# A change to a kernel

A Trainium2 kernel in raw Bass. Each change is traced through the code before it is run; then its result is given, and at the end why.

## The inputs

From the reference program:

~~~python
D_MODEL = 1024
BATCH = 1
SEQ = 2048
DEPTH = 1
MEM_LEN = 256
EPS = 1e-6
D_MIX = D_MODEL
RET_W = D_MIX // 4
RET_HEADS = 4
RET_HEAD_DIM = RET_W // RET_HEADS
RET_CHUNK = 128
ROPE_BASE = 10000.0
SSD_W = D_MIX // 2
SSD_HEAD_DIM = 64
SSD_HEADS = SSD_W // SSD_HEAD_DIM
SSD_GROUPS = 2
SSD_STATE = 128
SSD_CONV = 4
SSD_CHUNK = 128
SSD_XBC_W = SSD_W + 2 * SSD_GROUPS * SSD_STATE
S5_W = D_MIX - RET_W - SSD_W
S5_GROUP = 16
S5_GROUPS = S5_W // S5_GROUP
S5_STATE = 64
IN_SIZES = (RET_W, RET_W, RET_W, RET_W, SSD_W, SSD_XBC_W, SSD_HEADS, S5_W)
IN_COLS = RET_W * 4 + SSD_W + SSD_XBC_W + SSD_HEADS + S5_W
CROSS_HEADS = 4
CROSS_HEAD_DIM = D_MODEL // CROSS_HEADS
MOE_GROUPS = 4
EXPERTS_PER_GROUP = 8
N_EXPERTS = MOE_GROUPS * EXPERTS_PER_GROUP
TOP_K_INNER = 2
D_EXPERT = D_MODEL // 2
MOE_BLOCK = 128
kernel_name = "hybrid_ret_ssd_s5_hmoe"
F32 = jnp.float32
~~~

The reference program's inputs, by name, type and shape:

~~~text
x: float32 [1, 2048, 1024]
mem: float32 [1, 256, 1024]
norm_mix_g: float32 [1, 1024]
w_in: float32 [1, 1024, 2824]
ret_gn_g: float32 [1, 256]
ssd_conv_w: float32 [1, 4, 1024]
ssd_conv_b: float32 [1, 1024]
ssd_dt_bias: float32 [1, 8]
ssd_A_log: float32 [1, 8]
ssd_D: float32 [1, 8]
ssd_norm_g: float32 [1, 512]
s5_A_re: float32 [1, 16, 64]
s5_A_im: float32 [1, 16, 64]
s5_B_re: float32 [1, 16, 64, 16]
s5_B_im: float32 [1, 16, 64, 16]
s5_C_re: float32 [1, 16, 16, 64]
s5_C_im: float32 [1, 16, 16, 64]
s5_log_step: float32 [1, 16]
s5_D: float32 [1, 256]
s5_w_glu: float32 [1, 256, 256]
s5_b_glu: float32 [1, 256]
w_out: float32 [1, 1024, 1024]
norm_cross_g: float32 [1, 1024]
mem_norm_g: float32 [1024]
w_cq: float32 [1, 1024, 1024]
w_ck: float32 [1, 1024, 1024]
w_cv: float32 [1, 1024, 1024]
w_co: float32 [1, 1024, 1024]
norm_ffn_g: float32 [1, 1024]
w_route_group: float32 [1, 1024, 4]
b_route_group: float32 [1, 4]
w_route_expert: float32 [1, 1024, 32]
b_route_expert: float32 [1, 32]
w_gate: float32 [1, 32, 1024, 512]
w_up: float32 [1, 32, 1024, 512]
w_down: float32 [1, 32, 512, 1024]
norm_final_g: float32 [1024]
~~~

## The kernel

This version passes the check below. Parts that the changes do not touch are left out, as marked.

~~~python
from contextlib import ExitStack
import concourse.bass as bass
from concourse import mybir
import numpy as np
F32 = mybir.dt.float32
F16 = mybir.dt.float16
I32 = mybir.dt.int32
U32 = mybir.dt.uint32
ALU = mybir.AluOpType
ACT = mybir.ActivationFunctionType
AX = mybir.AxisListType
P = 128
D = 1024
KT = D // P
# ... lines 15 to 19 left out
EPS = 1e-6
RH, RD = 4, 64
# ... lines 22 to 29 left out
MEM = 256
NE, NGR, EPG, DE = 32, 4, 8, 512
NB = 2 * T // P + NE
USED_MIN = 2 * T // P
W_SCALE, N_SCALE = 2.0 ** 9, 2.0 ** 5
UNSCALE = 1.0 / (W_SCALE * N_SCALE)
K_ID, K_LE, K_GT, K_ONE, K_LT, K_IOTA = 0, 128, 256, 384, 512, 640
K_TOK = K_IOTA + P
K_GAM = K_TOK + NCH
K_HALF = K_GAM + 2 * RD
# ... lines 40 to 68 left out
def halves(t):
    a, b = list(t[:, :, :].shape)[1:]
    v = t[:, :, :].bitcast(F16).rearrange("p a b -> p (a b)").rearrange("p (h a b) -> p h a b", h=2, a=a)
    return v[:, 0], v[:, 1]
def products(pe, o, a, b, start=True, stop=True):
    n = len(a[0])
    for k in range(n):
        for j, (x, y) in enumerate(((0, 0), (0, 1), (1, 0))):
            ins = pe.matmul(o, a[x][k], b[y][k], start=start and k == 0 and j == 0, stop=stop and k == n - 1 and j == 2)
    return ins
class Chain:
    def __init__(self, eng, sem, turn=0, per=0):
        self.eng, self.sem, self.turn, self.per, self.n = eng, sem, turn, per, 0
# ... lines 82 to 87 left out
def mixer_projections(nc, env, dram):
# ... lines 89 to 92 left out
    with ExitStack() as ctx:
        def sb(name, shape, dt=F32):
            return ctx.enter_context(nc.sbuf_tensor(name, shape, dt))
        held = []
        def sem(name):
            held.append(nc.alloc_semaphore(name))
            return held[-1]
        wi = sb("wi", [P, 2, KT, COLS], F16)
        cst = sb("cst_a", [P, K_IOTA])
        gam = sb("gam", [P, 2 * RD])
        nhalf = sb("nhalf", [P, 64])
# ... lines 104 to 112 left out
        ss = sb("ss_a", [P, GC])
        ms = sb("ms_a", [P, GC])
# ... lines 115 to 118 left out
        junk = hnT[:, 6:8, :].rearrange("p a b -> p (a b)")
# ... lines 120 to 131 left out
        Y = sb("Y", [P, GC, RW + SW])
        HC, ROOMS = COLS // 2, 4
        stage = [t[:, :, :].rearrange("p a b -> p (a b)")[:, h * HC:(h + 1) * HC] for t in (Y, xc) for h in range(2)]
        pieces = [(kt, slice(h * HC, (h + 1) * HC), (2 * kt + h) % ROOMS, (2 * kt + h) // ROOMS) for kt in range(KT) for h in range(2)]
# ... lines 136 to 140 left out
        AB = E[:, :, :].rearrange("p (a h) l -> p a (h l)", a=2)
# ... lines 142 to 150 left out
        bank = [ctx.enter_context(nc.psum_tensor(f"bankA{i}", [P, 512], F32)) for i in range(8)]
        ident, le, gt, ones = (cst[:, k:k + P] for k in (K_ID, K_LE, K_GT, K_ONE))
        dt_, dtA = dts[:, 6, :, :], dts[:, 7, :, :]
        w_ld = [sem(f"w_in_loaded{i}") for i in range(ROOMS)]
        w_hi, w_lo, hn_lo = sem("w_in_nearest"), sem("w_in_rest"), sem("hn_rest")
# ... lines 156 to 158 left out
        big, taken, qk_done, qk_free = sem("big_done"), sem("big_taken"), sem("qk_done"), sem("rope_done")
# ... lines 160 to 170 left out
        ctx.enter_context(nc.allow_non_contiguous_dma(reason="gains by rows, loaded once"))
        block = ctx.enter_context(nc.Block())
# ... lines 173 to 215 left out
        def _(pool):
            pool.memset(S_r[:, :, :], 0.0).then_inc(s_set, 1)
            pool.memset(S_m[:, :, :], 0.0).then_inc(s_set, 1)
            pool.memset(hist[:, :, :], 0.0).then_inc(s_set, 1)
            pool.memset(qz[:, :, :, :], 0.0).then_inc(s_set, 1)
            pool.wait_ge(c_ld, 16 * 14)
            with pool.Fori(0, NG) as g:
                pool.wait_ge(ms_done, g + 1)
                pool.tensor_tensor(rstd[:, :], ms[:, :], nhalf[:, 0:GC], ALU.pow).then_inc(rs_done, 1)
                pool.wait_ge(mo_done, g * 2 + 2)
                pool.tensor_tensor(rso[:, :], mso[:, :], nhalf[:, 0:5 * GC], ALU.pow).then_inc(ro_done, 1)
# ... lines 227 to 439 left out
                def slot(n):
                    pe.wait_ge(taken, g * BIG + max(0, n - 3))
                    if 4 <= n < KT + 4:
                        pe.wait_ge(hn_lo, g * KT + n - 3)
                    return bank[n % 4]
# ... lines 445 to 539 left out
    return held
SBL = 8
SBN = T // SBL
# ... lines 543 to 549 stand in the diff
            return ctx.enter_context(nc.sbuf_tensor(name, shape, dt))
        def sem(name):
            return nc.alloc_semaphore(name)
        cst = sb("cst_b", [P, P])
# ... lines 554 to 569 left out
        U = sb("U5", [P, 2, SBL, S5W])
        Y5 = sb("Y5", [P, 2, SBL, S5W])
        big = sb("s5_big", [P, 8 * 1024])
# ... lines 573 to 586 left out
        Tm = sb("Tm", [P, GQ, LK])
# ... lines 588 to 594 stand in the diff
        zeroed, uc_ready, mb_ready, z_ready, y_taken = (sem("s5_zeroed"), sem("s5_u_sorted"), sem("s5_matrices"),
# ... lines 596 to 599 left out
        pre, gelu, gt_done, gt_taken, glu_done, glu_b, sig, s5_out, st = (
# ... lines 601 to 609 stand in the diff
                for r, a in enumerate(("s5_C_re", "s5_C_im")):
                    sp.dma_start(cnat[:, r, :, j, :], dram[a][0].rearrange("(a g) c p -> (g c) a p", a=2)).then_inc(ld, 16)
                for r, a in enumerate(("s5_B_re", "s5_B_im")):
                    sp.dma_start(bnat[j * S5P:(j + 1) * S5P, r, :, :], dram[a][0].rearrange("g p c -> p g c")).then_inc(ld, 16)
            sp.dma_start(step[:, :], dram["s5_log_step"][0].partition_broadcast(P)).then_inc(ld, 16)
            sp.dma_start(cst[:, :], dram["cst"][:, K_ID:K_ID + P]).then_inc(ld, 16)
# ... lines 616 to 623 stand in the diff
            for h in range(2):
                sp.wait_ge(s5_out, 4 * h + 4)
                sp.dma_start(dram["cat"].rearrange("(h b t) d -> h b t d", h=2, t=SBL)[h, :, :, RW + SW:], Y5[:, h, :, :]).then_inc(st, 16)
# ... lines 627 to 629 left out
        def _(pool):
            for h in held:
                pool.sem_clear(h)
# ... lines 633 to 638 stand in the diff
# ... lines 639 to 737 left out
            while n < SBN:
                b_r, b_i = (bc(t[:, :, n], 2, n) for t in (TC, TS))
                x, y = (tmp[i][:, :, 0:n] for i in range(2))
# ... lines 741 to 746 stand in the diff
            dve.wait_ge(u_ld, 32)
            with dve.Fori(0, S5G // GQ) as q:
# ... lines 749 to 751 left out
                for h in range(2):
                    src = U[:, h, :, bass.ds(q * GQ * S5C, GQ * S5C)].rearrange("p s (g c) -> p g s c", g=GQ)
# ... lines 754 to 790 left out
            for h in range(2):
                hh = slice(h * SBL, (h + 1) * SBL)
# ... lines 793 to 803 left out
            k = slice(2 * SBL - 2, 2 * SBL)
            dve.wait_ge(sig, SBL)
# ... lines 806 to 811 stand in the diff
            for r, C in enumerate((Cr, Ci)):
                act.activation(C[:, :, :].rearrange("p g c -> p (g c)"), bank[1][:, r * 256:(r + 1) * 256], ACT.Copy).then_inc(act0, 1)
            act.wait_ge(s1, env["s5_marks"][0])
            act.activation(r8[:, :], w[:, 1, :], ACT.Exp, scale=float(SBL)).then_inc(s2, 1)
            act.wait_ge(s2, 2)
            act.activation(w[:, 1, :], w[:, 1, :], ACT.Exp).then_inc(s2, 1)
# ... lines 818 to 823 stand in the diff
                    act.activation(UT[:, :, h * P:(h + 1) * P], bank[h][:, :].rearrange("p (g b) -> p g b", g=GQ), ACT.Copy).then_inc(ut_taken, 1)
# ... lines 825 to 834 left out
            for h in range(2):
                hh = slice(h * SBL, (h + 1) * SBL)
# ... lines 837 to 849 left out
        def _(pe):
            pe.wait_ge(ld, 16 * 17)
            for r in range(2):
                ins = pe.transpose(bank[0][:, r * S5G:(r + 1) * S5G], anat[:, r, :, :].rearrange("g a p -> g (a p)"), ident[0:S5G, 0:S5G])
            ins.then_inc(tr0, 1)
            for r in range(2):
# ... lines 856 to 861 stand in the diff
# ... lines 862 to 897 left out
            for j in range(SBL + 1):
# ... lines 899 to 906 left out
                if j:
# ... lines 908 to 911 left out
                    for a in range(2):
# ... lines 913 to 1019 stand in the diff
        nhalf = sb("nhalf_c", [P, GC])
        gc_, gf = sb("g_cross", [P, KT]), sb("g_ffn", [P, KT])
        X = sb("Xc", [P, GC, D])
# ... lines 1023 to 1033 stand in the diff
        qd, q_taken = sem("q_done"), sem("q_taken")
        sc, p_exp, p_max, p_ready = sem("scores_done"), sem("scores_exp"), sem("scores_max"), sem("probs_ready")
        pt, pt_taken = sem("probsT_done"), sem("probsT_taken")
        od, o_taken = sem("o_done"), sem("o_taken")
# ... lines 1038 to 1043 stand in the diff
        @block.sync
        def _(sp):
            xv, cv, hv, nv = (dram[k].rearrange("(g c p) d -> g p c d", c=GC, p=P) if k != "x" else
# ... lines 1047 to 1050 left out
            sp.dma_start(gc_[:, :], dram["norm_cross_g"][0].rearrange("(k p) -> p k", p=P)).then_inc(ld, 16)
            sp.dma_start(gf[:, :], dram["norm_ffn_g"][0].rearrange("(k p) -> p k", p=P)).then_inc(ld, 16)
            sp.dma_start(wr[:, :, 0:NGR], dram["w_route_group"][0].rearrange("(k p) n -> p k n", p=P)).then_inc(ld, 16)
# ... lines 1054 to 1064 stand in the diff
                sp.dma_start(hv[bass.ds(g, 1)].squeeze(0), H[:, :, :]).then_inc(h_st, 16)
# ... lines 1066 to 1074 left out
            sp.wait_ge(h_st, 16 * NG)
# ... lines 1076 to 1081 stand in the diff
                        pool.wait_ge(msd, g * 2 * GC + i * GC + c + 1)
                        pool.tensor_tensor(rs[:, i, c:c + 1], ms[:, i, c:c + 1], nhalf[:, 0:1], ALU.pow).then_inc(rsd, 1)
# ... lines 1084 to 1096 stand in the diff
                            act.wait_ge(pt, g * 2 * GC)
                        act.wait_ge(sq, g * 2 * GC + i * GC + c)
                        act.activation(Pm[:, 0, :, :].rearrange("p h m -> p (h m)"), H[:, c, :], ACT.Square, accum_out=ss[:, i, c:c + 1]).then_inc(sq, 1)
                    for kt in range(KT):
                        act.wait_ge(tr, g * 3 * KT + (i + 1) * KT + kt + 1)
                        act.activation(A[:, kt, :], bank[n % 4][:, :], ACT.Copy, scale=gain[:, kt:kt + 1]).then_inc(tr_taken, 1)
                        n += 1
# ... lines 1104 to 1111 stand in the diff
                            act.wait_ge(pt, g * 2 * GC + 2 * c + j + 1)
                            act.activation(A1[:, 4 * j:4 * j + 4, c * P:(c + 1) * P], bank[6 + j][:, :].rearrange("p (a b) -> p a b", a=4), ACT.Copy).then_inc(pt_taken, 1)
# ... lines 1114 to 1123 left out
                            take_pt(c - 1)
# ... lines 1125 to 1135 stand in the diff
                    for c in range(GC):
# ... lines 1137 to 1143 stand in the diff
                def scale(i, c):
                    dve.wait_ge(sq, g * 2 * GC + i * GC + c + 1)
                    dve.tensor_scalar(ms[:, i, c:c + 1], ss[:, i, c:c + 1], 1.0 / D, EPS, ALU.mult, ALU.add).then_inc(msd, 1)
                    dve.wait_ge(rsd, g * 2 * GC + i * GC + c + 1)
                    dve.tensor_scalar(X[:, c, :], H[:, c, :], rs[:, i, c:c + 1], None, ALU.mult).then_inc(xs, 1)
# ... lines 1149 to 1154 stand in the diff
                    ch.wait()
                    dve.tensor_tensor(Pm[:, c % 2, :, :], Pm[:, c % 2, :, :], bc(rc[:, c, :], 2, MEM), ALU.mult).then_inc(p_ready, 1)
                for c in range(GC):
                    for j in range(2):
                        dve.wait_ge(sc, g * 2 * GC + 2 * c + j + 1)
                        hh = slice(2 * j, 2 * j + 2)
                        ch.post(dve.tensor_reduce(mx[:, c, hh], bank[4 + j][:, :].rearrange("p (a b) -> p a b", a=2), AX.X, ALU.max))
                        ch.wait()
                        dve.tensor_scalar(nm[:, c, hh], mx[:, c, hh], -CD ** -0.5, None, ALU.mult).then_inc(p_max, 1)
# ... lines 1164 to 1169 stand in the diff
                dve.tensor_tensor(o, bank[6][:, 0:GC * (NGR + NE)].rearrange("p (c n) -> p c n", c=GC), bc(br[:, :], 1, GC), ALU.add).then_inc(rt_taken, 1)
                assert ch.n == DVE_TURN, ch.n
        @block.tensor
        def _(pe):
            pe.wait_ge(ld, 16 * 8)
            with pe.Fori(0, NG) as g:
                def transposes(i, n0, before):
                    for kt in range(KT):
                        n = n0 + kt
                        before(kt)
                        for c in range(GC):
                            ins = pe.transpose(bank[n % 4][:, c * P:(c + 1) * P], X[:, c, kt * P:(kt + 1) * P], ident[:, :])
                        ins.then_inc(tr, 1)
                def add_products(i, A, w):
                    for c in range(GC):
                        for j in range(2):
                            if c == 0:
                                if i == 0:
                                    pe.wait_ge(res_taken, g * 4 * GC)
                                else:
# ... lines 1190 to 1214 stand in the diff
                    for j in range(2):
# ... lines 1216 to 1233 left out
                pe.wait_ge(pt_taken, g * 2 * GC + 2 * GC)
# ... lines 1235 to 1247 stand in the diff
                for c in range(GC):
# ... lines 1249 to 1253 left out
SLOTS = 3
# ... lines 1255 to 1259 left out
def route(nc, env, dram, logits, gates, dest, destf, plan):
    with ExitStack() as ctx:
        def sb(name, shape, dt=F32):
            return ctx.enter_context(nc.sbuf_tensor(name, shape, dt))
        sem = nc.alloc_semaphore
        cst = sb("cst_r", [P, K_GAM])
# ... lines 1266 to 1272 left out
        both, before, cum, again = (sb(n, [P, NE, NCH]) for n in ("both", "before", "cum", "again"))
        nblk, start, end, used, rank, eq, t32 = (sb(n, [P, NE]) for n in ("nblk", "start", "end", "used", "rank", "eq", "t32"))
        cols, turns = sb("cols", [P, 4]), sb("turns_f", [P, 1])
        bank = [ctx.enter_context(nc.psum_tensor(f"bankR{i}", [P, 512], F32)) for i in range(2)]
        ld, s, a_s, cnt, marks = sem("r_consts"), sem("route_steps"), sem("route_exp"), sem("counts_done"), sem("pairs_marked_r")
# ... lines 1278 to 1283 left out
        block = ctx.enter_context(nc.Block())
        @block.sync
        def _(sp):
            sp.dma_start(cst[:, :], dram["cst"][:, 0:K_GAM]).then_inc(ld, 16)
        @block.scalar
        def _(act):
            act.wait_ge(s, env["r_marks"][0])
            act.activation(t4[:, :, :], G4[:, :, :], ACT.Exp).then_inc(a_s, 1)
            act.wait_ge(s, env["r_marks"][1])
            act.activation(E8[:, :, :], t8[:, :, :], ACT.Exp).then_inc(a_s, 1)
        @block.vector
        def _(dve):
# ... lines 1296 to 1383 left out
        def _(pe):
            pe.wait_ge(ld, 16)
            pe.wait_ge(marks, 1)
            pe.matmul(bank[0][:, :], lt, flat(both), start=True, stop=False)
            pe.wait_ge(marks, 2)
            pe.matmul(bank[0][:, :], ones, flat(before), start=False, stop=True)
            pe.matmul(bank[1][:, 0:NE], ones, cum[:, :, NCH - 1], start=True, stop=True).then_inc(cnt, 1)
            pe.wait_ge(marks, 3)
            for c, n, at in ((2, NB, 0), (0, NE, PL_EXPERT), (1, NE, PL_FREE)):
                ins = pe.transpose(bank[1][0:1, 2 * NE + at:2 * NE + at + n], cols[0:n, c:c + 1], cst[0:n, K_ID:K_ID + n])
            ins.then_inc(cnt, 1)
# ... lines 1395 to 1397 left out
        def sb(name, shape, dt=F32):
            return ctx.enter_context(nc.sbuf_tensor(name, shape, dt))
        sem = nc.alloc_semaphore
# ... lines 1401 to 1406 left out
        ident, iota, tok = sb("cst_e", [P, P]), sb("iota_e", [P, P]), sb("tok_e", [P, NCH])
# ... lines 1408 to 1410 left out
        gf = sb("g_ffn_e", [P, KT])
        bank = [ctx.enter_context(nc.psum_tensor(f"bankE{i}", [P, 512], F32)) for i in range(8)]
        ld = sem("e_consts")
        first_ld = [sem(f"first_{n}_loaded") for n in ("wg", "wu", "wd")]
        w_ld = [sem(f"weights_loaded{j}") for j in range(SLOTS)]
# ... lines 1416 to 1422 left out
        ctx.enter_context(nc.allow_non_contiguous_dma(reason="gains by rows, loaded once"))
        block = ctx.enter_context(nc.Block())
# ... lines 1425 to 1455 left out
        def _(pool):
            used = turns_used(pool)
            pool.wait_ge(rows_ok, 1)
            def gather(b):
                if b >= HB:
                    pool.wait_ge(xt, 2 * (b - HB) + 2)
                pool.indirect_dma_start(xr[b % HB][:, :], None, dram["xn_scr"], bass.IndirectOffsetOnAxis(ap=rows_of[:, b:b + 1], axis=0)).then_inc(x_ld[b % HB], 16)
            for b in range(USED_MIN):
                gather(b)
            for t in range(USED_MIN // HB, NT):
                with pool.If(used + 1 > t):
                    for i in range(HB):
                        gather(HB * t + i)
# ... lines 1469 to 1605 left out
def combine(nc, env, dram, gates, dest):
    with ExitStack() as ctx:
        def sb(name, shape, dt=F32):
            return ctx.enter_context(nc.sbuf_tensor(name, shape, dt))
        sem = nc.alloc_semaphore
        R = 4
        NTR = NCH // R
        H = [sb(f"hf{i}", [P, D]) for i in range(R)]
        Y = [[sb(f"yf{k}{i}", [P, D]) for i in range(R)] for k in range(2)]
        junk = sb("junk_f", [P, D])
        gb = sb("g_final", [P, D])
        nhalf = sb("nhalf_f", [P, 2])
        ss, ms, rs = (sb(n, [P, R]) for n in ("ss_f", "ms_f", "rs_f"))
        ld = sem("f_consts")
        h_ld, y_ld, st = ([sem(f"{n}{i}") for i in range(R)] for n in ("h_in", "y_in", "out_stored"))
        add1, add2, sq, msd, rsd, fin = (sem(n) for n in ("added_one", "added_two", "f_squares", "f_mean", "f_rstd", "f_ready"))
        block = ctx.enter_context(nc.Block())
        @block.sync
        def _(sp):
# ... lines 1625 to 1643 left out
        def _(pool):
            pool.wait_ge(ld, 32)
            def rstd(c):
                pool.wait_ge(msd, c + 1)
                pool.tensor_tensor(rs[:, c % R:c % R + 1], ms[:, c % R:c % R + 1], nhalf[:, 0:1], ALU.pow).then_inc(rsd, 1)
            for c in range(NCH):
                if c >= R:
                    rstd(c - R)
                    pool.wait_ge(add2, c - R + 1)
                for k in range(2):
                    pool.indirect_dma_start(Y[k][c % R][:, :], None, dram["ybuf"], bass.IndirectOffsetOnAxis(ap=dest[:, k, c:c + 1], axis=0)).then_inc(y_ld[c % R], 16)
            for c in range(NCH - R, NCH):
                rstd(c)
        @block.scalar
        def _(act):
            with act.Fori(0, NTR) as t:
                for i in range(R):
                    act.wait_ge(add2, t * R + i + 1)
                    act.wait_ge(sq, t * R + i)
                    act.activation(junk[:, :], H[i][:, :], ACT.Square, accum_out=ss[:, i:i + 1]).then_inc(sq, 1)
        @block.vector
        def _(dve):
            dve.wait_ge(ld, 32)
            with dve.Fori(0, NTR) as t:
                def norm(i):
                    dve.wait_ge(sq, t * R + i + 1)
                    dve.tensor_scalar(ms[:, i:i + 1], ss[:, i:i + 1], 1.0 / D, EPS, ALU.mult, ALU.add).then_inc(msd, 1)
                    dve.wait_ge(rsd, t * R + i + 1)
                    dve.scalar_tensor_tensor(H[i][:, :], H[i][:, :], rs[:, i:i + 1], gb[:, :], ALU.mult, ALU.mult).then_inc(fin, 1)
                for i in range(R):
# ... lines 1674 to 1679 left out
                    if i:
                        norm(i - 1)
                norm(R - 1)
# ... lines 1683 to 1701 stand in the diff
_INS = ["x", "mem", "norm_mix_g", "w_in", "ret_gn_g", "ssd_conv_w", "ssd_conv_b", "ssd_dt_bias", "ssd_A_log", "ssd_D",
# ... lines 1703 to 1712 left out
    arrays, dram = {}, {}
# ... lines 1714 to 1716 left out
        dram[name] = nc.dram_tensor(f"in_{name}", a.shape, mybir.dt.from_np(a.dtype), kind="ExternalInput").ap()
    for name, shape in _SCRATCH.items():
        dram[name] = nc.dram_tensor(f"scratch_{name}", shape, F32, kind="Internal").ap()
# ... lines 1720 to 1723 left out
~~~

## The check

Each version is built for the chip and then run in the instruction-level simulator with its race detector on. The run must end, and the outputs must be finite and agree with the reference within bounds. A version can fail by a data race, a semaphore race, a deadlock, NaN or inf, wrong values, a read of memory that it has not written, or a refusal by the build. The simulator fills memory that was never written with NaN and refuses most reads of bytes that still belong to an earlier tile. The race detector takes semaphore waits and drains, with what follows from them, as order. Queue order serves between TensorE's matmuls and transposes, except in the row-tile case below; on another engine it does not order a compute instruction's write after an earlier compute instruction's read, whatever the distance. It also counts as data races, when nothing orders them, two engines on one PSUM bank and 32-partition quadrant, reads included; two matmuls from different row tiles of one tiling mode into one bank and quadrant; and two Pool instructions in which different Q7 cores both read or both write the same 16 partitions, the cores being counted from each operand's start partition. A wait on an engine's compute instruction covers its earlier compute instructions. Most reads of SBUF or PSUM bytes last written under another tensor's name are refused, padding included.

## Change 1, to the kernel above

~~~diff
--- before.py
+++ after.py
@@ -543,7 +543,118 @@
 LK = SBL * S5C
 GQ = 4
 CODY = (6.28125, 0.0019350051879882812, 3.0199159819583e-07)
-def s5_mixer(nc, env, dram, held):
+CH, CD = 4, 256
+MT = MEM // P
+M_BANKS = 4
+def split_rows(pool, room, nearest, rest, steps, before):
+    pool.tensor_scalar(room, room, W_SCALE, None, ALU.mult).then_inc(steps, 1)
+    pool.wait_ge(steps, before + 1)
+    pool.tensor_copy(nearest, room).then_inc(steps, 1)
+    pool.wait_ge(steps, before + 2)
+    pool.tensor_tensor(rest, room, nearest, ALU.subtract).then_inc(steps, 1)
+class Memory:
+    def __init__(self, dram, sb, sem, bank, keys_t, values, wq, rooms_v):
+        self.dram, self.bank, self.keys_t, self.values, self.wq = dram, bank, keys_t, values, wq
+        self.wk, self.wv = wq[:, :, :, :].rearrange("p h k n -> p (h k n)").bitcast(F32).rearrange("p (k n) -> p k n", k=KT), rooms_v
+        self.mem, self.mT = sb("mem_t", [P, MT, D]), sb("mT", [P, KT, MEM])
+        self.ident, self.nhalf, self.gm = sb("cst_m", [P, P]), sb("nhalf_m", [P, MT]), sb("gm", [P, KT])
+        self.ss, self.ms, self.rs = sb("ss_m", [P, MT]), sb("ms_m", [P, MT]), sb("rs_m", [P, MT])
+        self.junk = self.mT[:, :, :].rearrange("p a b -> p (a b)").rearrange("p (m d) -> p m d", m=MT)
+        self.stage = [self.mem[:, :, :], self.junk]
+        self.ld, self.k_ld, self.v_ld = sem("mem_loaded"), sem("w_ck_loaded"), sem("w_cv_loaded")
+        self.sq, self.msd, self.rsd, self.xs = sem("mem_squares"), sem("mem_mean"), sem("mem_rstd"), sem("mem_scaled")
+        self.done, self.taken = sem("mem_results"), sem("mem_results_taken")
+        self.q_ld, self.q_split = [sem(f"w_cq_loaded{i}") for i in range(2)], sem("w_cq_split")
+        self.keys_done, self.all_done = KT, KT + 2 * MT
+    def loads(self, sp):
+        sp.dma_start(self.mem[:, :, :], self.dram["mem"][0].rearrange("(m p) d -> p m d", p=P)).then_inc(self.ld, 16)
+        sp.dma_start(self.ident[:, :], self.dram["cst"][:, K_ID:K_ID + P]).then_inc(self.ld, 16)
+        sp.dma_start(self.nhalf[:, :], self.dram["cst"][:, K_HALF:K_HALF + MT]).then_inc(self.ld, 16)
+        sp.dma_start(self.gm[:, :], self.dram["mem_norm_g"].rearrange("(k p) -> p k", p=P)).then_inc(self.ld, 16)
+    def weight_loads(self, sp):
+        rows = self.dram["w_ck"][0].rearrange("(k p) n -> p k n", p=P)
+        for h in range(2):
+            hh = slice(4 * h, 4 * h + 4)
+            sp.dma_start(self.wk[:, hh, :], rows[:, hh, :]).then_inc(self.k_ld, 16)
+        rows = self.dram["w_cv"][0].rearrange("(k p) n -> p k n", p=P)
+        for h in range(2):
+            sp.dma_start(self.wv[h], rows[:, 4 * h:4 * h + 4, :]).then_inc(self.v_ld, 16)
+    def query_loads(self, sp):
+        rows = self.dram["w_cq"][0].rearrange("(k p) n -> p k n", p=P)
+        sp.wait_ge(self.taken, self.all_done)
+        for n in range(KT // 2):
+            if n >= 2:
+                sp.wait_ge(self.q_split, 3 * (n - 1))
+            sp.dma_start(self.stage[n % 2], rows[:, 2 * n:2 * n + 2, :]).then_inc(self.q_ld[n % 2], 16)
+    def norm(self, pool):
+        pool.wait_ge(self.ld, 64)
+        pool.wait_ge(self.sq, MT)
+        pool.tensor_scalar(self.ms[:, :], self.ss[:, :], 1.0 / D, EPS, ALU.mult, ALU.add).then_inc(self.msd, 1)
+        pool.wait_ge(self.msd, 1)
+        pool.tensor_tensor(self.rs[:, :], self.ms[:, :], self.nhalf[:, :], ALU.pow).then_inc(self.rsd, 1)
+        pool.wait_ge(self.rsd, 1)
+        for m in range(MT):
+            pool.tensor_scalar(self.mem[:, m, :], self.mem[:, m, :], self.rs[:, m:m + 1], None, ALU.mult).then_inc(self.xs, 1)
+    def split_queries(self, pool):
+        for n in range(KT // 2):
+            k = slice(2 * n, 2 * n + 2)
+            pool.wait_ge(self.q_ld[n % 2], n // 2 * 16 + 16)
+            split_rows(pool, self.stage[n % 2], self.wq[:, 0, k, :], self.wq[:, 1, k, :], self.q_split, 3 * n)
+    def squares(self, act):
+        act.wait_ge(self.ld, 64)
+        for m in range(MT):
+            act.activation(self.junk[:, m, :], self.mem[:, m, :], ACT.Square, accum_out=self.ss[:, m:m + 1]).then_inc(self.sq, 1)
+    def take_results(self, act):
+        n = 0
+        for kt in range(0, KT, 2):
+            act.wait_ge(self.done, n + 1)
+            for j in range(2):
+                ins = act.activation(self.mT[:, kt + j, :], self.bank[n % M_BANKS][:, j * MEM:(j + 1) * MEM], ACT.Copy, scale=self.gm[:, kt + j:kt + j + 1])
+            ins.then_inc(self.taken, 1)
+            n += 1
+        for e in range(0, KT, 2):
+            act.wait_ge(self.done, n + 1)
+            act.activation(self.keys_t[:, e:e + 2, :], self.bank[n % M_BANKS][:, :].rearrange("p (a b) -> p a b", a=2), ACT.Copy).then_inc(self.taken, 1)
+            n += 1
+        for m in range(MT):
+            for h in range(2):
+                act.wait_ge(self.done, n + 1)
+                act.activation(self.values[:, m, h * 512:(h + 1) * 512], self.bank[n % M_BANKS][:, :], ACT.Copy).then_inc(self.taken, 1)
+                n += 1
+        assert n == self.all_done
+    def compute(self, pe):
+        def slot(n):
+            if n >= M_BANKS:
+                pe.wait_ge(self.taken, n - M_BANKS + 1)
+            return self.bank[n % M_BANKS]
+        n = 0
+        pe.wait_ge(self.ld, 64)
+        pe.wait_ge(self.xs, MT)
+        for kt in range(0, KT, 2):
+            o = slot(n)
+            for j in range(2):
+                for m in range(MT):
+                    ins = pe.transpose(o[:, j * MEM + m * P:j * MEM + (m + 1) * P], self.mem[:, m, (kt + j) * P:(kt + j + 1) * P], self.ident[:, :])
+            ins.then_inc(self.done, 1)
+            n += 1
+        pe.wait_ge(self.taken, KT // 2)
+        pe.wait_ge(self.k_ld, 32)
+        for e in range(0, KT, 2):
+            o = slot(n)
+            for j in range(2):
+                for kt in range(KT):
+                    ins = pe.matmul(o[:, j * MEM:(j + 1) * MEM], self.wk[:, kt, (e + j) * P:(e + j + 1) * P], self.mT[:, kt, :], start=(kt == 0), stop=(kt == KT - 1))
+            ins.then_inc(self.done, 1)
+            n += 1
+        pe.wait_ge(self.v_ld, 32)
+        for m in range(MT):
+            for h in range(2):
+                o = slot(n)
+                for kt in range(KT):
+                    ins = pe.matmul(o[:, :], self.mT[:, kt, m * P:(m + 1) * P], self.wv[kt // 4][:, kt % 4, h * 512:(h + 1) * 512], start=(kt == 0), stop=(kt == KT - 1))
+                ins.then_inc(self.done, 1)
+                n += 1
+def s5_mixer(nc, env, dram, held, keys_t, values, wq):
     DT2 = env["s5_turn"]
     with ExitStack() as ctx:
         def sb(name, shape, dt=F32):
@@ -588,7 +699,9 @@
         bank = [ctx.enter_context(nc.psum_tensor(f"bankB{i}", [P, 512], F32)) for i in range(4)]
         vbank = ctx.enter_context(nc.psum_tensor("vbank", [P, GQ, 2, SBN], F32))
         ident = cst[:, :]
+        rooms_v = [t.rearrange("p (k n) -> p k n", k=4) for t in (Y5[:, :, :, :].rearrange("p h s c -> p (h s c)"), big[:, 4096:])]
         no_rows = sb("no_rows", [P, D])
+        memory = Memory(dram, sb, sem, [vbank[:, i, :, :].rearrange("p k b -> p (k b)") for i in range(M_BANKS)], keys_t, values, wq, rooms_v)
         ld, u_ld = sem("s5_params_loaded"), sem("s5_u_loaded")
         tr0, s1, s2, act0 = sem("s5_params_transposed"), sem("s5_setup_dve"), sem("s5_setup_act"), sem("s5_C_taken")
         dve_t = sem("s5_turn_dve")
@@ -601,9 +714,11 @@
             sem("s5_plus_Du"), sem("s5_gelu"), sem("s5_gT_done"), sem("s5_gT_taken"), sem("s5_glu_done"),
             sem("s5_glu_bias"), sem("s5_sigmoid"), sem("s5_out"), sem("s5_stored"))
         y_clear = sem("ybuf_cleared")
+        ctx.enter_context(nc.allow_non_contiguous_dma(reason="gains by rows, loaded once"))
         block = ctx.enter_context(nc.Block())
         @block.sync
         def _(sp):
+            memory.loads(sp)
             for j in range(2):
                 for r, a in enumerate(("s5_A_re", "s5_A_im")):
                     sp.dma_start(anat[:, r, j, :], dram[a][0]).then_inc(ld, 16)
@@ -616,8 +731,10 @@
             sp.dma_start(d_bc[:, :], dram["s5_D"][0].partition_broadcast(P)).then_inc(ld, 16)
             sp.dma_start(b_bc[:, :], dram["s5_b_glu"][0].partition_broadcast(P)).then_inc(ld, 16)
             sp.dma_start(wglu[:, :, :], dram["s5_w_glu"][0].rearrange("(k p) n -> p k n", p=P)).then_inc(ld, 16)
+            memory.weight_loads(sp)
             for h in range(2):
                 sp.dma_start(U[:, h, :, :], dram["u_scr"].rearrange("(h b t) c -> h b t c", h=2, t=SBL)[h]).then_inc(u_ld, 16)
+            memory.query_loads(sp)
             sp.wait_ge(zeroed, 3)
             spare = dram["ybuf"].rearrange("(b p) d -> p b d", p=P)[:, USED_MIN:, :]
             sp.dma_start(spare, bc(no_rows[:, :], 1, NB - USED_MIN)).then_inc(y_clear, 16)
@@ -633,6 +750,8 @@
             pool.memset(no_rows[:, :], 0.0).then_inc(zeroed, 1)
             pool.memset(BZ[:, :, :], 0.0).then_inc(zeroed, 1)
             pool.memset(CZ[:, :, :], 0.0).then_inc(zeroed, 1)
+            memory.norm(pool)
+            memory.split_queries(pool)
         @block.vector
         def _(dve):
             ch = Chain(dve, s1)
@@ -741,6 +860,7 @@
                 cmul(TC[:, :, n + 1:2 * n + 1], TS[:, :, n + 1:2 * n + 1], TC[:, :, 1:n + 1], TS[:, :, 1:n + 1], b_r, b_i, x, y)
                 n *= 2
             do(ts, TS[hi], TS[hi], -1.0, None, ALU.mult)
+            dve.wait_ge(memory.done, memory.all_done)
             do(dve.memset, W1[:, :, 0:1], 0.0)
             do(dve.memset, W2[:, :, 0:1], 0.0)
             dve.wait_ge(zeroed, 3)
@@ -806,6 +926,7 @@
             tt(Yf[:, k, :], Yf[:, k, :], Uf[:, k, :], ALU.mult).then_inc(s5_out, 1)
         @block.scalar
         def _(act):
+            memory.squares(act)
             act.wait_ge(ld, 16 * 17)
             act.activation(w[:, 0, :], step[:, :], ACT.Exp).then_inc(s2, 1)
             act.wait_ge(tr0, 2)
@@ -818,6 +939,7 @@
             act.wait_ge(s1, env["s5_marks"][1])
             act.activation(w[:, 4, :], w[:, 2, :], ACT.Sin).then_inc(s2, 1)
             act.activation(w[:, 5, :], w[:, 6, :], ACT.Sin).then_inc(s2, 1)
+            memory.take_results(act)
             with act.Fori(0, S5G // GQ) as q:
                 for h in range(2):
                     act.wait_ge(ut_done, q * 2 + h + 1)
@@ -856,6 +978,8 @@
                 for a in range(2):
                     ins = pe.transpose(bank[1][:, (2 * r + a) * P:(2 * r + a + 1) * P], cnat[:, r, a, :, :].rearrange("q j p -> q (j p)"), ident)
             ins.then_inc(tr0, 1)
+            memory.compute(pe)
+            pe.wait_ge(memory.taken, memory.all_done)
             pe.wait_ge(act0, 2)
             pe.wait_ge(s1, 2)
             with pe.Fori(0, S5G // GQ) as q:
@@ -913,107 +1037,14 @@
                         for k in range(2):
                             ins = pe.matmul(bank[i % 2][:, a * S5W:(a + 1) * S5W], BmT[:, i % 2, 2 * a + k, :], wglu[:, k, :], start=(k == 0), stop=(k == 1))
                     ins.then_inc(glu_done, 1)
-CH, CD = 4, 256
-MT = MEM // P
-def mem_keys_values(nc, env, dram, KT_, V_):
+O_SCALE = 2.0 ** 3
+def cross_and_router(nc, env, dram, KT_, V_, wq, logits):
     with ExitStack() as ctx:
         def sb(name, shape, dt=F32):
             return ctx.enter_context(nc.sbuf_tensor(name, shape, dt))
         sem = nc.alloc_semaphore
-        wk, wv = sb("wck", [P, KT, D]), sb("wcv", [P, KT, D])
-        mem = sb("mem_t", [P, MT, D])
-        junk = sb("junk_m", [P, MT, D])
-        ident = sb("cst_m", [P, P])
-        nhalf = sb("nhalf_m", [P, MT])
-        gm = sb("gm", [P, KT])
-        ss, ms, rs = sb("ss_m", [P, MT]), sb("ms_m", [P, MT]), sb("rs_m", [P, MT])
-        mT = sb("mT", [P, KT, MEM])
-        bank = [ctx.enter_context(nc.psum_tensor(f"bankM{i}", [P, 512], F32)) for i in range(4)]
-        ld, w_ld = sem("mem_loaded"), sem("wck_wcv_loaded")
-        sq, msd, rsd, xs, done, taken = (sem("mem_squares"), sem("mem_mean"), sem("mem_rstd"), sem("mem_scaled"),
-                                         sem("mem_results"), sem("mem_results_taken"))
-        ctx.enter_context(nc.allow_non_contiguous_dma(reason="gains by rows, loaded once"))
-        block = ctx.enter_context(nc.Block())
-        @block.sync
-        def _(sp):
-            sp.dma_start(mem[:, :, :], dram["mem"][0].rearrange("(m p) d -> p m d", p=P)).then_inc(ld, 16)
-            sp.dma_start(ident[:, :], dram["cst"][:, K_ID:K_ID + P]).then_inc(ld, 16)
-            sp.dma_start(nhalf[:, :], dram["cst"][:, K_HALF:K_HALF + MT]).then_inc(ld, 16)
-            sp.dma_start(gm[:, :], dram["mem_norm_g"].rearrange("(k p) -> p k", p=P)).then_inc(ld, 16)
-            for wt, src in ((wk, "w_ck"), (wv, "w_cv")):
-                for h in range(2):
-                    sp.dma_start(wt[:, 4 * h:4 * h + 4, :], dram[src][0].rearrange("(k p) n -> p k n", p=P)[:, 4 * h:4 * h + 4, :]).then_inc(w_ld, 16)
-        @block.gpsimd
-        def _(pool):
-            pool.wait_ge(ld, 64)
-            pool.wait_ge(msd, 1)
-            pool.tensor_tensor(rs[:, :], ms[:, :], nhalf[:, :], ALU.pow).then_inc(rsd, 1)
-        @block.vector
-        def _(dve):
-            dve.wait_ge(sq, MT)
-            dve.tensor_scalar(ms[:, :], ss[:, :], 1.0 / D, EPS, ALU.mult, ALU.add).then_inc(msd, 1)
-            dve.wait_ge(rsd, 1)
-            for m in range(MT):
-                dve.tensor_scalar(mem[:, m, :], mem[:, m, :], rs[:, m:m + 1], None, ALU.mult).then_inc(xs, 1)
-        @block.scalar
-        def _(act):
-            act.wait_ge(ld, 64)
-            for m in range(MT):
-                act.activation(junk[:, m, :], mem[:, m, :], ACT.Square, accum_out=ss[:, m:m + 1]).then_inc(sq, 1)
-            n = 0
-            for kt in range(0, KT, 2):
-                act.wait_ge(done, n + 1)
-                for j in range(2):
-                    ins = act.activation(mT[:, kt + j, :], bank[n % 4][:, j * MEM:(j + 1) * MEM], ACT.Copy, scale=gm[:, kt + j:kt + j + 1])
-                ins.then_inc(taken, 1)
-                n += 1
-            for e in range(0, KT, 2):
-                act.wait_ge(done, n + 1)
-                act.activation(KT_[:, e:e + 2, :], bank[n % 4][:, :].rearrange("p (a b) -> p a b", a=2), ACT.Copy).then_inc(taken, 1)
-                n += 1
-            for m in range(MT):
-                for h in range(2):
-                    act.wait_ge(done, n + 1)
-                    act.activation(V_[:, m, h * 512:(h + 1) * 512], bank[n % 4][:, :], ACT.Copy).then_inc(taken, 1)
-                    n += 1
-        @block.tensor
-        def _(pe):
-            n = 0
-            def slot(n):
-                if n >= 4:
-                    pe.wait_ge(taken, n - 3)
-                return bank[n % 4]
-            pe.wait_ge(ld, 64)
-            pe.wait_ge(xs, MT)
-            for kt in range(0, KT, 2):
-                o = slot(n)
-                for j in range(2):
-                    for m in range(MT):
-                        ins = pe.transpose(o[:, j * MEM + m * P:j * MEM + (m + 1) * P], mem[:, m, (kt + j) * P:(kt + j + 1) * P], ident[:, :])
-                ins.then_inc(done, 1)
-                n += 1
-            pe.wait_ge(taken, KT // 2)
-            pe.wait_ge(w_ld, 64)
-            for e in range(0, KT, 2):
-                o = slot(n)
-                for j in range(2):
-                    for kt in range(KT):
-                        ins = pe.matmul(o[:, j * MEM:(j + 1) * MEM], wk[:, kt, (e + j) * P:(e + j + 1) * P], mT[:, kt, :], start=(kt == 0), stop=(kt == KT - 1))
-                ins.then_inc(done, 1)
-                n += 1
-            for m in range(MT):
-                for h in range(2):
-                    o = slot(n)
-                    for kt in range(KT):
-                        ins = pe.matmul(o[:, :], mT[:, kt, m * P:(m + 1) * P], wv[:, kt, h * 512:(h + 1) * 512], start=(kt == 0), stop=(kt == KT - 1))
-                    ins.then_inc(done, 1)
-                    n += 1
-def cross_and_router(nc, env, dram, KT_, V_, logits):
-    with ExitStack() as ctx:
-        def sb(name, shape, dt=F32):
-            return ctx.enter_context(nc.sbuf_tensor(name, shape, dt))
-        sem = nc.alloc_semaphore
-        wo_, wq, wc = sb("w_out_t", [P, KT, D]), sb("w_cq_t", [P, KT, D]), sb("w_co_t", [P, KT, D])
+        wo_ = sb("w_out_t", [P, KT, D])
+        wc = sb("w_co_t", [P, 2, KT, D], F16)
         wr = sb("w_route", [P, KT, NGR + NE])
         br = sb("b_route", [P, NGR + NE])
         ident = sb("cst_c", [P, P])
@@ -1023,11 +1054,15 @@
         H = sb("Hc", [P, GC, D])
         A1 = sb("A1", [P, KT, GT])
         A2 = sb("A2", [P, KT, GT])
+        A1s, A2s = halves(A1), halves(A2)
+        gcs = sb("g_cross_s", [P, KT])
+        stage = [A2[:, 4 * i:4 * i + 4, :].rearrange("p a b -> p (a b)").rearrange("p (k n) -> p k n", k=2) for i in range(2)]
+        pieces = [slice(2 * k, 2 * k + 2) for k in range(KT // 2)]
         Pm = sb("Pm", [P, 2, CH, MEM])
         ss, ms, rs = sb("ss_c", [P, 2, GC]), sb("ms_c", [P, 2, GC]), sb("rs_c", [P, 2, GC])
         mx, nm, sm, rc = (sb(n, [P, GC, CH]) for n in ("mx", "nm", "sm", "rc"))
         bank = [ctx.enter_context(nc.psum_tensor(f"bankC{i}", [P, 512], F32)) for i in range(8)]
-        ld, w_ld, cat_ld, h_ld = sem("c_consts_loaded"), [sem(f"{w}_loaded") for w in ("w_out", "w_cq", "w_co")], sem("cat_loaded"), sem("x_res_loaded")
+        ld, w_ld, cat_ld, h_ld = sem("c_consts_loaded"), sem("w_out_loaded"), sem("cat_loaded"), sem("x_res_loaded")
         tr, tr_taken = sem("transposes_done"), sem("transposes_taken")
         res, res_taken = sem("residual_products"), sem("residual_added")
         sq, msd, rsd, xs = sem("c_squares"), sem("c_mean"), sem("c_rstd"), sem("c_scaled")
@@ -1038,6 +1073,8 @@
         rt, rt_taken = sem("router_done"), sem("logits_taken")
         h_st, x_st = sem("h_stored"), sem("xn_stored")
         dve_c = sem("dve_steps_c")
+        in_room, w_split, gain_s = [sem(f"w_c_loaded{i}") for i in range(2)], sem("w_c_split"), sem("gain_scaled")
+        hn_lo, o_lo = sem("hn_rest_c"), sem("o_rest")
         DVE_TURN = env["dve_c"]
         ctx.enter_context(nc.allow_non_contiguous_dma(reason="gains by rows, loaded once"))
         block = ctx.enter_context(nc.Block())
@@ -1054,11 +1091,13 @@
             sp.dma_start(wr[:, :, NGR:], dram["w_route_expert"][0].rearrange("(k p) n -> p k n", p=P)).then_inc(ld, 16)
             sp.dma_start(br[:, 0:NGR], dram["b_route_group"][0].partition_broadcast(P)).then_inc(ld, 16)
             sp.dma_start(br[:, NGR:], dram["b_route_expert"][0].partition_broadcast(P)).then_inc(ld, 16)
-            for i, (wt, src) in enumerate(((wo_, "w_out"), (wq, "w_cq"), (wc, "w_co"))):
-                for h in range(2):
-                    sp.dma_start(wt[:, 4 * h:4 * h + 4, :], dram[src][0].rearrange("(k p) n -> p k n", p=P)[:, 4 * h:4 * h + 4, :]).then_inc(w_ld[i], 16)
-                if i == 0:
-                    sp.dma_start(H[:, :, :], xv[0]).then_inc(h_ld, 16)
+            for h in range(2):
+                sp.dma_start(wo_[:, 4 * h:4 * h + 4, :], dram["w_out"][0].rearrange("(k p) n -> p k n", p=P)[:, 4 * h:4 * h + 4, :]).then_inc(w_ld, 16)
+            sp.dma_start(H[:, :, :], xv[0]).then_inc(h_ld, 16)
+            for n, k in enumerate(pieces):
+                if n >= 2:
+                    sp.wait_ge(w_split, 3 * (n - 1))
+                sp.dma_start(stage[n % 2], dram["w_co"][0].rearrange("(k p) n -> p k n", p=P)[:, k, :]).then_inc(in_room[n % 2], 16)
             with sp.Fori(0, NG - 1) as g:
                 sp.wait_ge(xs, g * 2 * GC + 2 * GC)
                 sp.dma_start(nv[bass.ds(g, 1)].squeeze(0), X[:, :, :]).then_inc(x_st, 16)
@@ -1076,6 +1115,10 @@
         @block.gpsimd
         def _(pool):
             pool.wait_ge(ld, 16 * 8)
+            pool.tensor_scalar(gcs[:, :], gc_[:, :], N_SCALE, None, ALU.mult).then_inc(gain_s, 1)
+            for n, k in enumerate(pieces):
+                pool.wait_ge(in_room[n % 2], n // 2 * 16 + 16)
+                split_rows(pool, stage[n % 2], wc[:, 0, k, :], wc[:, 1, k, :], w_split, 3 * n)
             with pool.Fori(0, NG) as g:
                 for i in range(2):
                     for c in range(GC):
@@ -1084,13 +1127,14 @@
         @block.scalar
         def _(act):
             act.wait_ge(ld, 16 * 8)
+            act.wait_ge(gain_s, 1)
             with act.Fori(0, NG) as g:
                 n = 0
                 for kt in range(KT):
                     act.wait_ge(tr, g * 3 * KT + kt + 1)
                     act.activation(A1[:, kt, :], bank[n % 4][:, :], ACT.Copy).then_inc(tr_taken, 1)
                     n += 1
-                for i, (A, gain) in enumerate(((A1, gc_), (A1, gf))):
+                for i, (A, gain) in enumerate(((A1s[0], gcs), (A1, gf))):
                     for c in range(GC):
                         act.wait_ge(res_taken, g * 4 * GC + i * 2 * GC + 2 * c + 2)
                         if i == 0 and c == 0:
@@ -1104,8 +1148,10 @@
                     if i:
                         break
                     for e in range(KT):
+                        if e == 0:
+                            act.wait_ge(w_split, 3 * len(pieces))
                         act.wait_ge(qd, g * KT + e + 1)
-                        act.activation(A2[:, e, :], bank[n % 4][:, :], ACT.Copy).then_inc(q_taken, 1)
+                        act.activation(A2[:, e, :], bank[n % 4][:, :], ACT.Copy, scale=UNSCALE).then_inc(q_taken, 1)
                         n += 1
                     def take_pt(c):
                         for j in range(2):
@@ -1125,11 +1171,12 @@
                     take_pt(GC - 1)
                     for e in range(KT):
                         act.wait_ge(od, g * KT + e + 1)
-                        act.activation(A2[:, e, :], bank[n % 4][:, :], ACT.Copy).then_inc(o_taken, 1)
+                        act.activation(A2s[0][:, e, :], bank[n % 4][:, :], ACT.Copy, scale=O_SCALE).then_inc(o_taken, 1)
                         n += 1
         @block.vector
         def _(dve):
             dve.wait_ge(ld, 16 * 8)
+            dve.wait_ge(gain_s, 1)
             with dve.Fori(0, NG) as g:
                 ch = Chain(dve, dve_c, g, DVE_TURN)
                 def residual(i):
@@ -1137,7 +1184,11 @@
                         for j in range(2):
                             dve.wait_ge(res, g * 4 * GC + i * 2 * GC + 2 * c + j + 1)
                             hh = H[:, c, j * 512:(j + 1) * 512]
-                            dve.tensor_tensor(hh, hh, bank[4 + j][:, :], ALU.add).then_inc(res_taken, 1)
+                            if i == 0:
+                                ins = dve.tensor_tensor(hh, hh, bank[4 + j][:, :], ALU.add)
+                            else:
+                                ins = dve.scalar_tensor_tensor(hh, bank[4 + j][:, :], 1.0 / (W_SCALE * O_SCALE), hh, ALU.mult, ALU.add)
+                            ins.then_inc(res_taken, 1)
                         if c:
                             scale(i, c - 1)
                     scale(i, GC - 1)
@@ -1149,6 +1200,9 @@
                 dve.wait_ge(h_ld, g * 16 + 16)
                 dve.wait_ge(tr, g * 3 * KT + KT)
                 residual(0)
+                for kt in range(KT):
+                    dve.wait_ge(tr_taken, g * 3 * KT + KT + kt + 1)
+                    dve.scalar_tensor_tensor(A1s[1][:, kt, :], bank[kt % 4][:, :], gcs[:, kt:kt + 1], A1s[0][:, kt, :], ALU.mult, ALU.subtract).then_inc(hn_lo, 1)
                 def probs(c):
                     dve.wait_ge(p_exp, g * CH * GC + CH * c + CH)
                     ch.post(dve.reciprocal(rc[:, c, :], sm[:, c, :]))
@@ -1164,6 +1218,9 @@
                     if c:
                         probs(c - 1)
                 probs(GC - 1)
+                for e in range(KT):
+                    dve.wait_ge(o_taken, g * KT + e + 1)
+                    dve.scalar_tensor_tensor(A2s[1][:, e, :], bank[e % 4][:, :], O_SCALE, A2s[0][:, e, :], ALU.mult, ALU.subtract).then_inc(o_lo, 1)
                 residual(1)
                 dve.wait_ge(rt, g + 1)
                 o = logits[:, bass.ds(g * GC, GC), :]
@@ -1190,25 +1247,32 @@
                                     pe.wait_ge(p_exp, g * CH * GC + CH * GC)
                             else:
                                 pe.wait_ge(res_taken, g * 4 * GC + i * 2 * GC + 2 * c + j - 1)
-                            for kt in range(KT):
-                                ins = pe.matmul(bank[4 + j][:, :], A[:, kt, c * P:(c + 1) * P], w[:, kt, j * 512:(j + 1) * 512], start=(kt == 0), stop=(kt == KT - 1))
+                            if i == 0:
+                                for kt in range(KT):
+                                    ins = pe.matmul(bank[4 + j][:, :], A[:, kt, c * P:(c + 1) * P], w[:, kt, j * 512:(j + 1) * 512], start=(kt == 0), stop=(kt == KT - 1))
+                            else:
+                                ins = products(pe, bank[4 + j][:, :], [[a[:, kt, c * P:(c + 1) * P] for kt in range(KT)] for a in A],
+                                               [[w[:, h, kt, j * 512:(j + 1) * 512] for kt in range(KT)] for h in range(2)])
                             ins.then_inc(res, 1)
                 pe.wait_ge(cat_ld, g * 16 + 16)
                 transposes(0, 0, lambda kt: pe.wait_ge(tr_taken, g * 3 * KT + max(kt - 3, 0)))
                 pe.wait_ge(tr_taken, g * 3 * KT + KT)
-                pe.wait_ge(w_ld[0], 32)
+                pe.wait_ge(w_ld, 32)
                 pe.wait_ge(rt_taken, g)
                 add_products(0, A1, wo_)
                 pe.wait_ge(xs, g * 2 * GC + GC)
-                transposes(1, KT, lambda kt: pe.wait_ge(tr_taken, g * 3 * KT + KT + kt - 3))
+                def both_taken(kt):
+                    pe.wait_ge(tr_taken, g * 3 * KT + KT + kt - 3)
+                    if kt >= 4:
+                        pe.wait_ge(hn_lo, g * KT + kt - 3)
+                transposes(1, KT, both_taken)
                 pe.wait_ge(tr_taken, g * 3 * KT + 2 * KT)
-                pe.wait_ge(w_ld[1], 32)
+                pe.wait_ge(hn_lo, g * KT + KT)
                 for e in range(KT):
                     if e >= 4:
                         pe.wait_ge(q_taken, g * KT + e - 3)
-                    for kt in range(KT):
-                        ins = pe.matmul(bank[e % 4][:, :], wq[:, kt, e * P:(e + 1) * P], A1[:, kt, :], start=(kt == 0), stop=(kt == KT - 1))
-                    ins.then_inc(qd, 1)
+                    w = [[wq[:, h, kt, e * P:(e + 1) * P] for kt in range(KT)] for h in range(2)]
+                    products(pe, bank[e % 4][:, :], w, [[A1s[h][:, kt, :] for kt in range(KT)] for h in range(2)]).then_inc(qd, 1)
                 pe.wait_ge(q_taken, g * KT + KT)
                 def turn_probs(c):
                     pe.wait_ge(p_ready, g * GC + c + 1)
@@ -1235,13 +1299,15 @@
                 for e in range(KT):
                     if e >= 4:
                         pe.wait_ge(o_taken, g * KT + e - 3)
+                        pe.wait_ge(o_lo, g * KT + e - 3)
                     h = e // 2
                     for m in range(MT):
                         ins = pe.matmul(bank[e % 4][:, :], V_[:, m, e * P:(e + 1) * P], A1[:, 2 * h + m, :], start=(m == 0), stop=(m == MT - 1))
                     ins.then_inc(od, 1)
                 pe.wait_ge(o_taken, g * KT + KT)
-                pe.wait_ge(w_ld[2], 32)
-                add_products(1, A2, wc)
+                pe.wait_ge(o_lo, g * KT + KT)
+                pe.wait_ge(w_split, 3 * len(pieces))
+                add_products(1, A2s, wc)
                 pe.wait_ge(xs, g * 2 * GC + 2 * GC)
                 transposes(2, 2 * KT, lambda kt: pe.wait_ge(tr_taken, g * 3 * KT + 2 * KT + max(kt - 3, 0)))
                 pe.wait_ge(tr_taken, g * 3 * KT + 3 * KT)
@@ -1683,19 +1749,19 @@
 def program(nc, dram):
     env = {"dve_a": 96, "s5_turn": 32, "s5_marks": (4, 13), "dve_c": 12, "r_marks": (6, 13)}
     held = mixer_projections(nc, env, dram)
-    s5_mixer(nc, env, dram, held)
-    nc.extend_free_semaphores([s.num for s in held])
     with ExitStack() as ctx:
         def sb(name, shape, dt=F32):
             return ctx.enter_context(nc.sbuf_tensor(name, shape, dt))
         logits, gates = sb("logits", [P, NCH, NGR + NE]), sb("gates", [P, 2, NCH])
         dest, destf = sb("dest", [P, 2, NCH], U32), sb("destf", [P, 2, NCH])
         plan = sb("plan", [1, PL_END], I32)
-        with ExitStack() as kv:
-            keys_t = kv.enter_context(nc.sbuf_tensor("keysT", [P, KT, MEM], F32))
-            values = kv.enter_context(nc.sbuf_tensor("values", [P, MT, D], F32))
-            mem_keys_values(nc, env, dram, keys_t, values)
-            cross_and_router(nc, env, dram, keys_t, values, logits)
+        with ExitStack() as kept:
+            keys_t = kept.enter_context(nc.sbuf_tensor("keysT", [P, KT, MEM], F32))
+            values = kept.enter_context(nc.sbuf_tensor("values", [P, MT, D], F32))
+            wq = kept.enter_context(nc.sbuf_tensor("w_cq_t", [P, 2, KT, D], F16))
+            s5_mixer(nc, env, dram, held, keys_t, values, wq)
+            nc.extend_free_semaphores([s.num for s in held])
+            cross_and_router(nc, env, dram, keys_t, values, wq, logits)
         route(nc, env, dram, logits, gates, dest, destf, plan)
         experts(nc, env, dram, destf, plan)
         combine(nc, env, dram, gates, dest)
~~~

### Trace

1. Hunks, in order.
- `split_rows` and class `Memory` are added. They carry the old memory-side work: tensors `mem_t`, `mT`, `cst_m`, `nhalf_m`, `gm`, `ss_m`, `ms_m`, `rs_m`, and 12 semaphores.
- `s5_mixer` takes `keys_t, values, wq`. `rooms_v` views `Y5` and `big[:, 4096:]`; the memory banks are views of `vbank`.
- SP gets `loads`, `weight_loads`, `query_loads`; Pool gets `norm`, `split_queries`; DVE gets one wait; ACT gets `squares`, `take_results`; PE gets `compute` and one wait.
- `mem_keys_values` is removed. In cross, `wq` comes from outside and `wc` is a two-half F16 tensor staged through `A2`.
- Cross gains `gcs`, `A1s`, `A2s`, `in_room`, `w_split`, `gain_s`, `hn_lo`, `o_lo`. The query and output products become split-F16.
- `program` allocates the kept tensors before `s5_mixer`.

2. Shapes of the aliases. `wq` is 2·8·1024·2 = 32768 bytes per partition. Bitcast to F32 that is 8192 elements, `k=8` by 1024, so `wk` fits exactly. `Y5` is 2·8·256 = 4096 elements, and `big[:, 4096:]` is 4096 of 8192; each becomes [P,4,1024]. `mT` is 8·256 = 2048 = 2·1024 for `junk`. `vbank[:, i]` is 2·256 F32 = 2048 bytes, one bank each. With four `bankB` tensors that is eight banks.

3. Does the memory pipeline count correctly? In `compute`, n goes 0–3 (transposes), 4–7 (keys), 8–11 (values): 12 = `all_done` = 8 + 2·2. `slot(4)` waits `taken` ≥ 1, `slot(11)` waits 8. ACT takes n = 0..11 in the same bank order. In the transpose stage each increment hangs on the second of two copies, so a count covers the whole bank. No bank is shared by PE and ACT at one time.

4. `junk` is `mT`. ACT writes it in `squares`, then again in `take_results`. Is the second write ordered? `sq` ≥ 2 releases Pool, `xs` ≥ 2 releases PE, `done` ≥ 1 releases ACT. That chain orders it. Pool scales `mem` in place after `pool.wait_ge(self.sq, MT)`, so after ACT's reads; `ms` and `rs` each have a wait between producer and reader.

5. `wq` holds `w_ck` as F32 and is later overwritten by the query halves. SP waits `taken` ≥ 12 before the first query DMA. That implies `done` 12, so PE has read `wk`, `mT` and `mem`. Pool writes `wq` only after `q_ld`. Loads by hand: n=0 and n=1 go free, n=2 waits `q_split` ≥ 3, n=3 waits ≥ 6. Pool waits 16, 16, 32, 32 on two separate semaphores, so no two DMAs in flight share one. In `split_rows`, `before + 1` and `before + 2` order the in-place scale, the copy and the subtraction. All operands are SBUF, legal for Pool. The keys were loaded under the name `w_cq_t`, so the F32 reads are of the same tensor.

6. Value rooms. PE reads them until `done` 12. DVE passes `dve.wait_ge(memory.done, memory.all_done)` before `W1`, `W2` and its loop. ACT reaches its loop only after `take_results`, and PE only after `taken` 12. Whether the earlier setup on DVE, or the `BZ`/`CZ` memsets, lies in `big`'s upper half is decided by left-out lines. The printed wait sits before the `W1` and `W2` memsets and after the `cmul` loop.

7. Could the queues wait in a ring? PE enters `compute` after the parameter transposes and both `tr0` increments. ACT reaches `take_results` after `s1` ≥ 13, and the sines it makes there sit, in the printed order, ahead of DVE's new wait. PE's wait for `s1` ≥ 2 comes later. SP issues `w_ck`, `w_cv` and U before blocking in `query_loads`; Pool has finished the three `zeroed` memsets before `norm`. Pool needs `q_ld`, SP needs `q_split` of two pieces back. No cycle among the printed waits.

8. Hand-over to cross. Nothing inside the block waits for the last `q_split`. The readers sit in the next Block, as readers of `keys_t` and `values` did after the old block; the last `taken` increments there had no waiter either. The boundary carries both.

9. Cross weight staging. `A2` is 4096 elements, giving two rooms of 2048. Pieces n=2 and 3 wait `w_split` ≥ 3 and 6; final count 12. ACT's first write of `A2` in the query stage waits `w_split` ≥ 12, and PE waits the same before `wc`. SP blocks before its Fori, but Pool needs only `ld` and `in_room`, both issued already.

10. `A1s`. ACT writes half 0 of A1's bytes while the F32 cat transposes were PE's operand. Its wait on `tr` ≥ g·24 + 8 + kt + 1 comes after PE's `add_products(0, …)` on the same queue, and the Trainium skill's TensorE page states that matmuls complete in program order. DVE writes half 1 after `tr_taken`, so it follows. Bank reuse at kt=4 waits `tr_taken` g·24+9 and `hn_lo` g·8+1; at kt=7, g·24+12 and g·8+4. For kt=0..3 the prior users are transposes 4..7, covered by `tr_taken` g·24+5..8. ACT and DVE do not read one bank together: DVE waits for ACT's copy of that kt.

11. PE waits `hn_lo` g·8+8 before the query products, which overwrite banks 0–3. `take_pt` rewrites A1 as F32 after `pt`, which PE raises after all queries and after that `hn_lo` wait. So DVE's reads of half 0 are over.

12. `A2s`. ACT overwrites the F32 queries with F16 outputs after `od`, later on PE than the scores. DVE's half 1 waits `o_taken`. For e=4..7 PE waits both `o_taken` and `o_lo` e−3; both totals are awaited before `add_products(1, A2s, wc)`. In the next turn ACT writes A2 after `qd`, which follows those reads. Bank indices agree: ACT's n is 16 at queries and 24 at outputs, both 0 modulo 4, matching `e % 4`.

13. Scales. Queries: 2^9·2^5 undone by `UNSCALE`. Outputs: 2^9·2^3 undone by `1.0 / (W_SCALE * O_SCALE)`. The dropped low×low term is about 2^-22 relative. `scalar_tensor_tensor` has one PSUM tensor input each time, within the PSUM page's limit. None of the new DVE steps uses `ch.post`, so the `DVE_TURN` assertion stays at 12.

14. Could DVE, PE and ACT block each other in cross? DVE's `hn_lo` loop follows `residual(0)`, which already released `xs`; ACT's copies need only `tr`. The `o_lo` loop comes before `residual(1)`, whose products wait for it. No cycle.

15. Space and semaphores. Roughly 67 KiB joins the s5 phase (48 KiB kept, 16 KiB `mem`/`mT`, small ones), and 12 semaphores now come before the held ones are freed. Both totals depend on left-out lines.

16. Weighing. No printed line shows a fault. The riskiest new access is the DMA of `w_cv` into `Y5` and the upper half of `big` while setup runs; `dve.wait_ge(memory.done, memory.all_done)` closes its visible side. The remaining doubts are that room's hidden users and the s5 space total. The forecast is a pass.

Verdict before the run: it passes the check (chance of passing: 78 in 100).

### Result

The version passed the check.

## Why change 1 passed

A near version was refused by the build:

~~~text
ValueError: I-2420: Engine Pool is invalid for TensorScalarPtr instruction. Must be DVE. A scalar_tensor_tensor runs only on the Vector engine (DVE), and the compiler refuses the program. Use nc.vector.scalar_tensor_tensor
  line 1760, in program: s5_mixer(nc, env, dram, held, keys_t, values, wq)
  line 742, in s5_mixer: @block.gpsimd
  line 750, in _: memory.split_queries(pool)
  line 598, in split_queries: pool.scalar_tensor_tensor(self.wq[:, 1, k, :], self.stage[n % 2], W_SCALE, self.wq[:, 0, k, :], ALU.mult, ALU.subtract).then_inc(self.q_split, 1)
~~~

From that version to this one:

~~~diff
--- before.py
+++ after.py
@@ -547,4 +547,10 @@
 MT = MEM // P
 M_BANKS = 4
+def split_rows(pool, room, nearest, rest, steps, before):
+    pool.tensor_scalar(room, room, W_SCALE, None, ALU.mult).then_inc(steps, 1)
+    pool.wait_ge(steps, before + 1)
+    pool.tensor_copy(nearest, room).then_inc(steps, 1)
+    pool.wait_ge(steps, before + 2)
+    pool.tensor_tensor(rest, room, nearest, ALU.subtract).then_inc(steps, 1)
 class Memory:
     def __init__(self, dram, sb, sem, bank, keys_t, values, wq, rooms_v):
@@ -579,5 +585,5 @@
         for n in range(KT // 2):
             if n >= 2:
-                sp.wait_ge(self.q_split, 2 * (n - 1))
+                sp.wait_ge(self.q_split, 3 * (n - 1))
             sp.dma_start(self.stage[n % 2], rows[:, 2 * n:2 * n + 2, :]).then_inc(self.q_ld[n % 2], 16)
     def norm(self, pool):
@@ -594,7 +600,5 @@
             k = slice(2 * n, 2 * n + 2)
             pool.wait_ge(self.q_ld[n % 2], n // 2 * 16 + 16)
-            pool.tensor_scalar(self.wq[:, 0, k, :], self.stage[n % 2], W_SCALE, None, ALU.mult).then_inc(self.q_split, 1)
-            pool.wait_ge(self.q_split, 2 * n + 1)
-            pool.scalar_tensor_tensor(self.wq[:, 1, k, :], self.stage[n % 2], W_SCALE, self.wq[:, 0, k, :], ALU.mult, ALU.subtract).then_inc(self.q_split, 1)
+            split_rows(pool, self.stage[n % 2], self.wq[:, 0, k, :], self.wq[:, 1, k, :], self.q_split, 3 * n)
     def squares(self, act):
         act.wait_ge(self.ld, 64)
@@ -1093,5 +1097,5 @@
             for n, k in enumerate(pieces):
                 if n >= 2:
-                    sp.wait_ge(w_split, 2 * (n - 1))
+                    sp.wait_ge(w_split, 3 * (n - 1))
                 sp.dma_start(stage[n % 2], dram["w_co"][0].rearrange("(k p) n -> p k n", p=P)[:, k, :]).then_inc(in_room[n % 2], 16)
             with sp.Fori(0, NG - 1) as g:
@@ -1115,7 +1119,5 @@
             for n, k in enumerate(pieces):
                 pool.wait_ge(in_room[n % 2], n // 2 * 16 + 16)
-                pool.tensor_scalar(wc[:, 0, k, :], stage[n % 2], W_SCALE, None, ALU.mult).then_inc(w_split, 1)
-                pool.wait_ge(w_split, 2 * n + 1)
-                pool.scalar_tensor_tensor(wc[:, 1, k, :], stage[n % 2], W_SCALE, wc[:, 0, k, :], ALU.mult, ALU.subtract).then_inc(w_split, 1)
+                split_rows(pool, stage[n % 2], wc[:, 0, k, :], wc[:, 1, k, :], w_split, 3 * n)
             with pool.Fori(0, NG) as g:
                 for i in range(2):
@@ -1148,5 +1150,5 @@
                     for e in range(KT):
                         if e == 0:
-                            act.wait_ge(w_split, 2 * len(pieces))
+                            act.wait_ge(w_split, 3 * len(pieces))
                         act.wait_ge(qd, g * KT + e + 1)
                         act.activation(A2[:, e, :], bank[n % 4][:, :], ACT.Copy, scale=UNSCALE).then_inc(q_taken, 1)
@@ -1305,5 +1307,5 @@
                 pe.wait_ge(o_taken, g * KT + KT)
                 pe.wait_ge(o_lo, g * KT + KT)
-                pe.wait_ge(w_split, 2 * len(pieces))
+                pe.wait_ge(w_split, 3 * len(pieces))
                 add_products(1, A2s, wc)
                 pe.wait_ge(xs, g * 2 * GC + 2 * GC)
~~~

Each weight piece becomes two F16 halves on Pool, and the second half needs a scale and a subtraction. This version does that in `split_rows` with three plain forms: `pool.tensor_scalar(room, room, W_SCALE, ...)`, `pool.tensor_copy(nearest, room)` and `pool.tensor_tensor(rest, room, nearest, ALU.subtract)`.

The near version made the first half with a `pool.tensor_scalar` and fused the scale and the subtraction of the second half in `pool.scalar_tensor_tensor(...)`. The build stopped at that call in `split_queries`: "Engine Pool is invalid for TensorScalarPtr instruction. Must be DVE." The deciding rule comes from the message. The same call stood in the cross block for `wc`; the build stopped before reaching it, so its refusal is likely but not run. The other `scalar_tensor_tensor` calls of this version are on `dve`.

The rewrite has a cost that must be kept level: three increments per piece instead of two. Both SP waits became `3 * (n - 1)`, so piece 2 waits 3 and piece 3 waits 6. Both final waits became `3 * len(pieces)`, 12 for four pieces. Inside, `before + 1` and `before + 2` order the in-place scale, the copy and the subtraction. A leftover factor of 2 would free a room before the subtraction has read it (not run).

On a chip. No chip run of this version is shown, and a pass in the simulator leaves that open.

The trace in hindsight. The forecast was right. Step 5 decided it: it walked the waits 3 and 6 and the order inside `split_rows`. On the near version's fault it says only "All operands are SBUF, legal for Pool", which checks memory and leaves the instruction form unexamined, so that risk was closed in passing. Step 16 ranks the `w_cv` rooms as riskiest instead. Steps 6 and 15 rested on left-out lines; the result settles both for the simulator: no setup access to the rooms clashed, and SBUF space and semaphores sufficed.

To carry over. When elementwise work is put on Pool, check each instruction form against the engine as well as its operands' memory: `scalar_tensor_tensor` is refused there. When one call becomes two, recount every wait on its semaphore.
